# A change to a kernel

A Trainium2 kernel in raw Bass. Each change is traced through the code before it is run; then its result is given, and at the end why.

## The inputs

From the reference program:

~~~python
D_MODEL = 1024
BATCH = 1
SEQ = 512
DEPTH = 1
CHUNK = 64
QBLK = 128
N_MIXERS = 4
N_MEM = 256
ATT_HEADS = 16
ATT_HD = D_MODEL // ATT_HEADS
ML_HEADS = 4
ML_DK = D_MODEL // 2 // ML_HEADS
ML_DV = D_MODEL // ML_HEADS
GLA_HEADS = 4
GLA_DK = D_MODEL // 2 // GLA_HEADS
GLA_DV = D_MODEL // GLA_HEADS
GLA_RANK = 16
GLA_TAU = 16.0
XA_HEADS = 4
XA_HD = D_MODEL // XA_HEADS
D_FF = 2816
CONV_W = 3
DN_ALPHA = (2.0 * DEPTH) ** 0.25
DN_BETA = (8.0 * DEPTH) ** -0.25
LN_EPS = 1e-5
RMS_EPS = 1e-6
FOX_F_BIAS = 2.0
ML_F_BIAS = 3.0
SB_IN = 3 * D_MODEL
FOX_IN = 3 * D_MODEL + ATT_HEADS
ML_WIDTHS = [ML_HEADS * ML_DK, ML_HEADS * ML_DK, ML_HEADS * ML_DV, ML_HEADS * ML_DV, ML_HEADS, ML_HEADS]
GLA_WIDTHS = [GLA_HEADS * GLA_DK, GLA_HEADS * GLA_DK, GLA_HEADS * GLA_DV, GLA_HEADS * GLA_DV, GLA_RANK]
F32 = jnp.float32
DEPTH_2 = 2
N_A = DEPTH_2 // 2
N_B = DEPTH_2 - N_A
EPS = 1e-6
D_FF_2 = ((8 * D_MODEL + 3 * 256 - 1) // (3 * 256)) * 256
SSM_EXPAND = 2
CONV_W_2 = 4
def setup_inputs(seed=0):
    out = dict(first_inputs(seed))
    for name, value in second_inputs(seed + 1).items():
        if name != "x":
            out[name + "_2"] = value
    return out
def setup_inputs(seed=0):
    import zlib
    import numpy as np
    out = dict(_drawn_inputs(seed))
    spreads = {}
    factors = {'ffn_conv_b': 3.667, 'cmp_pos_k_2': 7.18}
    for name, (base, spread) in spreads.items():
        noise = np.random.default_rng([zlib.crc32(name.encode()), seed]).standard_normal(out[name].shape)
        drawn = base * np.exp(spread * noise) if base else spread * noise
        out[name] = __import__('jax').numpy.asarray(drawn.astype(out[name].dtype))
    for name, factor in factors.items():
        out[name] = (out[name] * factor).astype(out[name].dtype)
    return out
~~~

## The kernel

This version passes the check below. Parts that the changes do not touch are left out, as marked.

~~~python
from contextlib import ExitStack, contextmanager
import numpy as np
import concourse.bass as bass
from concourse import mybir
F32 = mybir.dt.float32
F32R = mybir.dt.float32r
BF16 = mybir.dt.bfloat16
ALU = mybir.AluOpType
ACT = mybir.ActivationFunctionType
AX = mybir.AxisListType
P = 128
SEQ, D = 512, 1024
# ... lines 13 to 21 left out
HD, ROT = 64, 16
KV, QG = 4, 4
N_CMP, CMP = 31, 32
# ... lines 25 to 28 left out
class Turns:
# ... lines 30 to 40 left out
    def loop(self, eng, count, steps):
        before = dict(self.seen)
        self.step = {s.name: n for s, n in steps.items()}
# ... lines 44 to 47 left out
        grown = {k: v - before.get(k, 0) for k, v in self.seen.items() if v != before.get(k, 0)}
        assert grown == {k: v for k, v in self.step.items() if v}, f"a turn waits for {grown}, given {self.step}"
        for k, v in grown.items():
# ... lines 51 to 127 left out
def build(nc, a, out):
# ... lines 129 to 149 left out
    ident_b = place("ident_b", [P, P], BF16)
    strict_b = place("strict_b", [P, P], BF16)
    causal_b = place("causal_b", [P, P], BF16)
# ... lines 153 to 253 left out
    pn = place("pn", [P, 2, CAUSAL], at=o)
    late = [place(f"pn_late{b}", [P, CAUSAL], at=WHI + 8192 + 16384 * b) for b in range(2)]
    turned_even = place("turned_even", [P, CAUSAL], at=o + 2 * CAUSAL * 4); o += 16384
    kv8 = place("kv8", [P, 8, SEQ], at=o)
    q_u = place("q_u", [P, KC, SEQ], at=o)
    q_st = place("q_st", [P, QG, SEQ], F32R, at=o)
    v_st = place("v_st", [P, TB, 2, HD], at=o + 8192)
    turned_odd = place("turned_odd", [P, CAUSAL], at=o + 10240)
    o += 16384
    kdup_h = place("kdup_h", [P, 2 * KV, SEQ], F32R, at=o); o += 16384
    kcp = place("kcp", [P, 2, 16, KV * N_CMP], at=o)
    kdup_l = place("kdup_l", [P, 2 * KV, SEQ], F32R, at=o); o += 16384
    v_all = place("v_all", [P, TB, 2 * KV * HD], at=o)
    o += 16384
    rot_t = place("rot_t", [P, 2, 2, SEQ], at=o)
    pc = place("pc", [P, TB, 4 * QG, CMP], at=o)
    vb_g = place("vb_g", [P, QG * HD], at=o + 4096); o += 8192
    select = place("select", [P, 5, P], at=o); o += 2560
    hid_v = place("hid_v", [P, 2, KV, QG, CMP], at=o)
    vbd = place("vbd", [P, KV, QG * HD], at=o); o += 4096
    gates = place("gates", [P, TB, 48], at=COLS)
    nst = place("nst", [P, 4, 4, TB], at=o); o += 256
    assert o <= arena_end, (o, arena_end)
    kcph = [place(f"kcph{w}", [P, 16, KV * N_CMP], F32R, at=ARENA + 16384 * w) for w in range(2)]
    kcpl = place("kcpl", [P, 2, 16, KV * N_CMP], F32R, at=ARENA + 49152)
    rotary = place("rotary", [P, 2, SEQ], at=WIDE)
    rotary_q = place("rotary_q", [P, 2, SEQ], at=ARENA)
    rot_q = place("rot_q", [P, 2, 2, SEQ], at=ARENA + 4096)
    w_gate_h = place("w_gate_h", [P, KC, 48], F32R, at=WIDE)
    w_gate_l = place("w_gate_l", [P, KC, 48], F32R, at=WIDE + 1536)
    gates_t = place("gates_t", [P, SEQ], at=WIDE + 3072)
    pct = place("pct", [P, KV, SEQ], at=WIDE)
    hid_k = place("hid_k", [P, 2, KV, CMP], at=WIDE + 4096)
    hid_rows = place("hid_rows", [P, 2, 256], at=ARENA + 14336)
    w2v = place("w2v", [P, 2, HD], at=WIDE + 5120)
    w_gate = place("w_gate", [P, KC, 48], at=WIDE + 4096)
    cmp_mask = place("cmp_mask", [P, TB * CMP + QG], at=WIDE + 6144)
    w2k = place("w2k", [P, 2, 2, HD], at=WIDE + 7168)
    cst2 = place("cst2", [P, 4, TB * 4 * QG], at=WIDE + 7168)
    kcmp = place("kcmp", [P, KV, CMP], at=SUFFIX)
    SCORE_BANK = (4, 2, 0, 2)
# ... lines 295 to 300 stand in the diff
        return (turned_odd if n % 2 else turned_even)[:, off:off + w]
    ROUNDS = ([(0, t) for t in range(4)], [(1, 1), (1, 2), (1, 3), (3, 3)], [(2, 2), (2, 3)])
    ROUND_STRIPS = ((0,), (1, 3), (2,))
    S_STRIPS = {0: 0, 1: 512, 3: 896, 2: 1024}
    ps = ctx.enter_context(nc.psum_tensor("ps", [P, 8, 512], F32))
    raw_full = [sem("raw_full0"), sem("raw_full1")]
    hi_ready = sem("hi_ready")
    unit_ready = sem("unit_ready")
    marks = sem("marks")
    bank_free = sem("bank_free")
    params = sem("params")
    mem_in = sem("mem_in")
    ident_in = sem("ident_in")
    x_loaded = [sem(f"x_loaded{t}") for t in range(TB)]
    h_loaded = sem("h_loaded")
    first_w = sem("first_w")
    first_hi = sem("first_hi")
    first_ready = sem("first_ready")
    x_hi = sem("x_hi")
    x_lo = sem("x_lo")
    gb_in = sem("gb_in")
    turned = sem("turned")
    shaped = sem("shaped")
    turned_hi = sem("turned_hi")
    turned_free = sem("turned_free")
    set_up = sem("set_up")
    dve_step = sem("dve_step")
    act_step = sem("act_step")
    h_sum = sem("h_sum")
    norm_moments = sem("norm_moments")
    norm_root = sem("norm_root")
    moments = sem("moments")
    rstd_ready = sem("rstd_ready")
    h_ready = sem("h_ready")
    evac_hi = sem("evac_hi")
    sp_summed = sem("sp_summed")
    sp_hi = sem("sp_hi")
    sp_lo = sem("sp_lo")
    own_half = sem("own_half")
    z_ready = sem("z_ready")
    capped = sem("capped")
# ... lines 342 to 426 left out
    n_scores = sem("n_scores")
    n_max = sem("n_max")
    n_exps = sem("n_exps")
# ... lines 430 to 433 left out
    n_odd = sem("n_odd")
# ... lines 435 to 457 left out
    def feature_units(w, c0):
        v = w.rearrange("(k p) c -> p k c", p=P)
        return lambda i: v[:, :, bass.ds(c0 + 256 * i, 256)]
# ... lines 461 to 472 left out
    def token_units(w, c0, k0, nk):
        v = w.rearrange("(k p) c -> p k c", p=P)
        return lambda i: v[:, k0:k0 + nk, bass.ds(c0 + 512 * i, 512)]
    UNITS = (((0, 0),), ((1, 0),), ((0, 1), (0, 3)), ((1, 1), (1, 3)), ((0, 2), (1, 2)))
# ... lines 477 to 482 left out
    W_OFF = {0: 0, 1: 512, 3: 896, 2: 1024}
    def keys_of(sb):
        return SEQ - P * sb
    D_OFF = {0: 0, 1: 512, 3: 896, 2: 1024}
    def decay_strip(slot, kb):
        bank, c0 = [(3 * slot, 0), (3 * slot + 1, 0), (3 * slot + 2, 0), (3 * slot + 1, 384)][kb]
        return bank, c0, D_OFF[kb], SEQ - P * kb
    HEAD_PAIRS = SSM_H // 2
    ROW_USERS = []
    for pair in range(HEAD_PAIRS):
        if pair == 0:
            ROW_USERS.append(("cb", 0))
        elif pair % 4 == 3 and pair // 4 + 1 < SSM_G:
# ... lines 496 to 501 left out
    def _(sp_q):
        turns = Turns()
# ... lines 504 to 511 left out
        def feature_loads(pairs, w, c0):
            with turns.loop(sp_q, pairs, {unit_ready: 2}) as i:
                for u in range(2):
                    load(feature_units(w, c0)(2 * i + u))
        def token_loads(halves, w, c0, kc=KC):
            units = -(-kc // 4)
            with turns.loop(sp_q, halves, {unit_ready: units}) as i:
                for u in range(units):
                    k0, nk = unit_chunks(kc, u)
                    load(token_units(w, c0, k0, nk)(i), n=nk * 512)
# ... lines 522 to 541 left out
        def program():
# ... lines 543 to 579 left out
            def query_loads(g, pair):
                for side in range(2):
                    for part, x in enumerate((acth, actl)):
                        sp_q.dma_start(q_st[HD * part:HD * part + HD, 2 * pair + side, :].bitcast(F32),
# ... lines 584 to 587 left out
            with turns.loop(sp_q, KV - 1, {n_scores: 32}) as g:
                for pair in range(2):
                    sp_q.wait_ge(n_scores, turns(n_scores, 16))
# ... lines 591 to 601 left out
    def _(pe):
        turns = Turns()
        def product3(o, lh, ll, rh, rl, start, stop):
            nc.tensor.matmul(o, ll, rh, start=start, stop=False, skip_group_check=True)
            nc.tensor.matmul(o, lh, rl, start=False, stop=False, skip_group_check=True)
            return nc.tensor.matmul(o, lh, rh, start=False, stop=stop, skip_group_check=True)
# ... lines 608 to 625 left out
        def turn_block(t, ready, factors=None):
            if ready is not None:
                pe.wait_ge(ready, turns(ready))
            for j in range(2):
                pe.wait_ge(turned_free, turns(turned_free))
                bank = 4 + (2 * t + j) % 4
                for c in range(4):
# ... lines 633 to 636 left out
                    else:
                        last = nc.tensor.matmul(o, x, factors[:, t, :], start=c == 0, stop=True,
                                                skip_group_check=True)
# ... lines 640 to 667 left out
        def first_pair(before, turn, free=bank_free):
# ... lines 669 to 763 left out
        def stick_breaking():
            def score(bank, pair, hd, sb, start):
                half, c0 = slice(HD * hd, HD * hd + HD), unit_cols(hd, sb)
                return nc.tensor.matmul(ps[:, bank, c0:c0 + keys_of(sb)], k_t[half, pair, P * sb:P * sb + P],
                                        q_t[half, pair, P * sb:SEQ], start=start, stop=False,
                                        skip_group_check=True)
            def mask(bank, hd, sb):
                c0 = unit_cols(hd, sb)
                return nc.tensor.matmul(ps[:, bank, c0:c0 + P], ident_b[:], strict_b[:], start=False, stop=False,
                                        skip_group_check=True)
# ... lines 774 to 827 left out
            def sums(pair, bank, members):
                low = sp_l[pair % 3]
                for part in (sp_h[:, pair % 2, :], low):
                    for hd, sb in members:
                        c0, n = unit_cols(hd, sb), keys_of(sb)
                        for j in range(sb, min(sb + 2, TB)):
                            nj, off = keys_of(j), pair_cols(hd, j)
                            last = nc.tensor.matmul(ps[:, bank, c0 + n - nj:c0 + n],
                                                    (neg_suffix if j == sb else neg_before)[:], part[:, off:off + nj],
                                                    start=False, stop=part is low and j == min(sb + 1, TB - 1),
                                                    skip_group_check=True)
# ... lines 839 to 869 left out
            def values(pair):
                pe.wait_ge(o_free, 2 + pair)
                pe.wait_ge(w_ready, 5 * pair + 5)
                for sb in range(TB):
                    for hd in range(2):
                        half, c0 = slice(HD * hd, HD * hd + HD), P * pair + HD * hd
                        last = nc.tensor.matmul(ps[half, 7, P * sb:SEQ], v_s[:, sb, c0:c0 + HD],
                                                wts[hd][:, W_OFF[sb]:W_OFF[sb] + keys_of(sb)], start=sb == 0,
                                                stop=sb == TB - 1, skip_group_check=True)
# ... lines 879 to 891 left out
        def head_scores(hd):
            if hd == 0:
                pe.wait_ge(turned_free, turns.seen["turned_free"] + 4)
            for t in range(TB):
# ... lines 896 to 901 left out
                for c in range(2):
                    last = nc.tensor.matmul(ps[:, bank, MEM * (t % 2):MEM * (t % 2) + MEM],
                                            qx[:, 2 * hd + c, P * t:P * t + P], kx[:, 2 * hd + c, :],
                                            start=t % 2 == 0 and c == 0, stop=c == 1, skip_group_check=True)
# ... lines 906 to 1003 left out
        def duplicates(first):
            for n in range(first, first + KV):
# ... lines 1006 to 1039 left out
        def compressed_heads():
# ... lines 1041 to 1043 left out
            for g in range(KV):
                for c in range(2):
                    last = nc.tensor.matmul(ps[:, 5, HD * g:HD * g + HD],
                                            hid_v[:, c, g, :, :], w2v[:, c, :],
                                            start=g == 0 and c == 0, stop=c == 1, skip_group_check=True)
            last.then_inc(cmp_ready, 1)
        def gate_products():
            pe.wait_ge(gate_lo, 1)
            for k in range(KC):
                last = product3(ps[0:48, 4, :], w_gate_h[:, k, :], w_gate_l[:, k, :], acth[:, k, :], actl[:, k, :],
                                k == 0, k == KC - 1)
            last.then_inc(gates_raw, 1)
        def gates_turn():
            pe.wait_ge(gates_kept, 1)
            for t in range(TB):
                last = nc.tensor.transpose(ps[:, 5, 48 * t:48 * t + 48], gates_t[0:48, P * t:P * t + P],
                                           ident[0:48, 0:48])
            last.then_inc(gates_turned, 1)
        def compressed_weights(part):
            if part == 0:
                pe.wait_ge(cmp_kept, 1)
            else:
                pe.wait_ge(c_args, 1)
            for c in range(4):
                if part:
                    pe.wait_ge(bank_free, turns.seen["bank_free"] + c + 1)
                for side in range(2):
                    half = slice(HD * side, HD * side + HD)
                    for tb in range(TB):
                        c0 = CMP * (4 * tb + c)
                        last = nc.tensor.matmul(ps[:, 6 + side, c0:c0 + CMP],
                                                q_u[half, 4 * part + c, P * tb:P * tb + P],
                                                kcmp[half, 2 * part + c // 2, :],
                                                start=tb == 0 and c == 0, stop=True, skip_group_check=True)
            last.then_inc(c_scores, 1)
        def turn_compressed(part):
            pe.wait_ge(c_probs, part + 1)
            for g in (2 * part, 2 * part + 1):
                for tb in range(TB):
                    last = nc.tensor.transpose(ps[:, 4 + g, P * tb:P * tb + P], pc[:, tb, QG * g:QG * g + QG, :],
                                               ident[:])
                last.then_inc(c_turned, 1)
# ... lines 1086 to 1100 stand in the diff
                    m, off = SEQ - P * sb, S_STRIPS[sb]
                    for side in range(2):
                        half = slice(HD * (1 - side), HD * (2 - side))
                        nc.tensor.matmul(ps[half, 6 + pair, P * sb:SEQ], v_st[:, sb, w, :],
                                         turned_strips(n + side, off, m), start=w == 0 and sb == 0, stop=False,
                                         skip_group_check=True)
            def copied(job, r):
                sem, count, step = (n_odd, job + 1, 8) if r == 1 else (n_hi, 2 * job + 1 + r // 2, 16)
                before = turns.seen.get(sem.name, 0) + count
                pe.wait_ge(sem, before if turns.turn is None else turns.turn * step + before)
            def pair_outputs(pair, g):
                nc.tensor.matmul(ps[:, 6 + pair, :], vb_g[:, P * pair:P * pair + P], pct[:, g, :], start=False,
                                 stop=True, skip_group_check=True).then_inc(n_outs, 1)
            def group(g, final):
                for n in range(2 * QG):
                    if n + 2 == QG:
                        pe.wait_ge(q_in[1], turns(q_in[1], 64))
                    if n + 2 < 2 * QG:
                        job_scores(n + 2, g)
                    elif not final:
                        if n + 2 == 2 * QG:
                            pe.wait_ge(q_in[0], turns(q_in[0], 64))
                        job_scores(n + 2 - 2 * QG, g + 1)
                    if n == 2:
                        pe.wait_ge(v_in, turns(v_in, 2))
                        pe.wait_ge(n_taken, turns(n_taken))
                    if n == QG + 2:
                        pe.wait_ge(n_taken, turns(n_taken))
                    for r, blocks in enumerate(ROUNDS):
                        if n and n % 2 == 0:
                            copied(n - 1, r)
# ... lines 1132 to 1146 stand in the diff
                    copied(2 * QG - 1, r)
                    head_outputs(2 * QG - 2, ROUND_STRIPS[r])
                pair_outputs(1, g)
                turns.seen["n_hi"] = turns.seen.get("n_hi", 0) + 4 * QG
                turns.seen["n_odd"] = turns.seen.get("n_odd", 0) + 2 * QG
            pe.wait_ge(q_in[0], turns(q_in[0], 64))
            job_scores(0, 0, True)
            turn_compressed(1)
            job_scores(1, 0)
            with turns.loop(pe, KV - 1, {q_in[0]: 64, q_in[1]: 64, v_in: 2, n_exps: 32, n_scaled: 32, n_hi: 16,
                                         n_odd: 8, n_taken: 2}) as g:
                group(g, False)
            group(KV - 1, True)
            pe.wait_ge(n_taken, PAIRS0 + 2 * KV)
        def turn_chunks():
            for j in range(4):
                pe.wait_ge(convolved, turns(convolved))
                pe.wait_ge(tok_free, turns(tok_free))
                for t in range(TB):
                    last = nc.tensor.transpose(ps[:, 4 + j, P * t:P * t + P], conv4[:, j, P * t:P * t + P], ident[:])
                last.then_inc(tok_turned, 1)
        def gates_and_sums():
            pe.wait_ge(wdt_lo, 1)
            pe.wait_ge(tok_free, turns.seen["tok_free"] + 4)
            for k in range(KC):
                last = product3(ps[0:SSM_H, 4, :], wdt_h[:, k, :], wdt_l[:, k, :], acth[:, k, :], actl[:, k, :],
                                k == 0, k == KC - 1)
            last.then_inc(dt_raw, 1)
            banks_out(conv_done)
            banks_out()
            feature_turn(acth, actl)
            pe.wait_ge(dt_kept, 1)
            for t in range(TB):
                last = nc.tensor.transpose(ps[:, 6, SSM_H * t:SSM_H * t + SSM_H], dt_t[0:SSM_H, P * t:P * t + P],
                                           ident[0:SSM_H, 0:SSM_H])
            last.then_inc(dt_turned, 1)
            feature_turn(acth, actl)
            pe.wait_ge(dta_ready, 1)
            upper, ones = causal6[:, 0:P], causal6[:, P:2 * P]
            for t in range(TB):
                o = ps[:, 5, SSM_H * t:SSM_H * t + SSM_H]
                if t % 2:
                    nc.tensor.matmul(o, ones, dta[:, t - 1, :], start=True, stop=False, skip_group_check=True)
                nc.tensor.matmul(o, upper, dta[:, t, :], start=t % 2 == 0, stop=True, skip_group_check=True)
            for t in range(2):
                last = nc.tensor.matmul(ps[:, 5, P:P + SSM_H], ones, dta[:, t, :], start=t == 0, stop=t == 1,
                                        skip_group_check=True)
# ... lines 1194 to 1208 left out
        def group_products(g):
            n = ROW_USERS.index(("cb", g))
            row_slot_free(n)
            for kb in (0, 1, 3, 2):
                bank, c0, _, w = decay_strip(n % 2, kb)
                last = nc.tensor.matmul(ps[:, bank, c0:c0 + w], bct[:, g, P * kb:P * kb + P],
                                        bct[:, 4 + g, P * kb:SEQ], start=kb != 3, stop=True, skip_group_check=True)
            last.then_inc(cb_ready, 1)
        def head_rows(hd):
            n = ROW_USERS.index(("head", hd))
            row_slot_free(n)
            for kb in (0, 1, 3, 2):
                bank, c0, _, w = decay_strip(n % 2, kb)
                nc.tensor.matmul(ps[:, bank, c0:c0 + w], pick[:, hd:hd + 1].to_broadcast([P, P]), acs_t[:, P * kb:SEQ],
                                 start=kb != 3, stop=False, skip_group_check=True)
            for kb, twice in ((0, 1), (1, 2), (2, 1)):
                bank, c0, _, w = decay_strip(n % 2, kb)
                blocks = ps[:, bank, :].rearrange("p (b c) -> p b c", c=P)[:, 0:1 + 3 * (twice - 1):3, :]
                last = nc.tensor.matmul(blocks, causal_b[:], ident_b[:].unsqueeze(1).to_broadcast([P, twice, P]),
                                        start=False, stop=True, skip_group_check=True)
            last.then_inc(acs_rows, 1)
        def pair_output(pair):
# ... lines 1231 to 1236 left out
            for kb in range(TB):
                for part in range(2):
                    for side in range(2):
                        hd, half = 2 * pair + side, slice(HD * side, HD * side + HD)
                        x = tok[:, g, kb, HD * (hd % HPG):HD * (hd % HPG) + HD]
                        off, n = D_OFF[kb], SEQ - P * kb
                        if part == 0:
                            nc.tensor.matmul(ps[half, bank, P * kb:SEQ], xdt[:, pair % 2, kb, half], decay[:, hd % 4, off:off + n],
                                             start=kb == 0, stop=False, skip_group_check=True)
                        else:
                            last = nc.tensor.matmul(ps[half, bank, P * kb:P * kb + P], x, skip[:, pair % 2, side, :],
                                                    start=False, stop=kb == TB - 1, skip_group_check=True)
            last.then_inc(pair_y, 1)
        def sum_squares(c):
# ... lines 1251 to 1253 left out
            nc.tensor.matmul(ps[:, 7, :], share[:], sq[:, c % 2, :], start=c % 4 == 0, stop=c % 4 == 3,
                             skip_group_check=True).then_inc(squares_in, 1)
# ... lines 1256 to 1379 left out
    def _(act):
        turns = Turns()
# ... lines 1382 to 1477 left out
        def stick_breaking():
            PARTS = (slice(0, 1024), slice(1024, PAIR_COLS))
            EARLY_PARTS = (slice(0, 1024), slice(1024, 2048), slice(2048, PAIR_COLS))
            def early_exponentials(parts):
                for n in parts:
                    c = EARLY_PARTS[n]
                    act.wait_ge(capped, n + 1)
                    nc.scalar.activation(sp[0][:, c], sp[0][:, c], ACT.Exp).then_inc(act_step, 1)
# ... lines 1486 to 1490 left out
            def exponentials(pair, n):
                x = sp[pair % 3][:, PARTS[n]]
                act.wait_ge(capped, STRIP_PARTS + 2 * (pair - 1) + n + 1)
                nc.scalar.activation(x, x, ACT.Exp).then_inc(act_step, 1)
# ... lines 1495 to 1498 left out
            def weights(pair, u):
# ... lines 1500 to 1502 left out
                if u < 4:
                    off = W_OFF[UNITS[u][0][1]]
                    last = nc.scalar.activation(wts[u % 2][:, off:off + 512], ps[:, bank, :], ACT.Exp)
                else:
                    for hd in range(2):
                        last = nc.scalar.activation(wts[hd][:, W_OFF[2]:W_OFF[2] + 256],
                                                    ps[:, bank, 256 * hd:256 * hd + 256], ACT.Exp)
# ... lines 1510 to 1552 left out
        def exps(hd):
# ... lines 1554 to 1556 left out
            for t in range(TB):
                nc.scalar.activation(px[:, hd % 2, t, :],
                                     ps[:, SCORE_BANK[hd] + t // 2, MEM * (t % 2):MEM * (t % 2) + MEM], ACT.Exp,
# ... lines 1560 to 1615 left out
        def branch_blocks(kc, home, squares, last=False, following=None):
            units = -(-kc // 4)
            part, _ = home
# ... lines 1619 to 1627 left out
            for t in range(TB):
                act.wait_ge(marks, turns(marks))
                nc.scalar.activation(part(t, 0), in_chunks(ps[:, t, :]), ACT.Copy).then_inc(branch_out, 1)
            split(1)
            for t in range(TB):
                act.wait_ge(branch_out, FREE0 + turns(branch_out))
                half_square(0, t, part(t, 0))
# ... lines 1635 to 1663 left out
        def gated_ffn(layer, last=False, following=None):
# ... lines 1665 to 1677 left out
        def conv_pairs(pairs, first, to_tokens):
            with turns.loop(act, pairs, PAIR | {conv_done: 4, tok_turned: 4 * to_tokens}) as i:
                for u in range(2):
                    for j in range(2):
                        b = 2 * u + j
                        act.wait_ge(marks, turns(marks))
                        c = 4 * i + (first + b)
# ... lines 1685 to 1699 left out
        def mamba():
# ... lines 1701 to 1712 left out
            nc.scalar.activation(heads[:, 1, :], heads[:, 1, :], ACT.Exp).then_inc(a_ready, 1)
# ... lines 1714 to 1716 left out
            for i in range(4):
                for u in range(2):
# ... lines 1719 to 1723 left out
                    if (i, u) == (1, 0):
                        act.wait_ge(dt_cap, 1)
                        nc.scalar.activation(dt_e[:], dt_e[:], ACT.Exp).then_inc(act_step, 1)
# ... lines 1727 to 1731 left out
        def scan():
            def group_copies(g):
# ... lines 1734 to 1737 left out
                for kb, w in ((0, 512), (1, 512), (2, 256)):
                    bank, c0, off, _ = decay_strip(n % 2, kb)
                    last = nc.scalar.activation(cbm[:, g % 2, off:off + w], ps[:, bank, c0:c0 + w], ACT.Copy)
                last.then_inc(cb_out, 1)
            def head_decay(hd):
# ... lines 1743 to 1746 left out
                for kb in range(TB):
                    bank, c0, off, w = decay_strip(n % 2, kb)
                    last = nc.scalar.activation(decay[:, hd % 4, off:off + w], ps[:, bank, c0:c0 + w], ACT.Exp,
# ... lines 1750 to 1756 left out
            def root(g):
# ... lines 1758 to 1762 left out
                nc.scalar.activation(group_rstd[:], group_rstd[:], ACT.Exp, scale=-0.5).then_inc(group_root, 1)
# ... lines 1764 to 1774 left out
            for step in range(HEAD_PAIRS + 7):
                if step < HEAD_PAIRS:
                    if step == 0:
                        group_copies(0)
                    elif ("cb", step // 4 + 1) in SLOT_OF and step % 4 == 3:
# ... lines 1780 to 1788 left out
        def rotated_out(dst, banks, first=0):
            for b in range(first, first + banks):
# ... lines 1791 to 1818 left out
                split(1)
            hidden_columns(1)
        def query_copies(pair, behind):
            for b in range(4):
                act.wait_ge(marks, turns(marks))
                nc.scalar.activation(q_u[:, 4 * pair + b, :], ps[:, b, :], ACT.Copy, scale=0.125).then_inc(bank_free, 1)
                if b % 2 and (pair, b) != (1, 3):
                    split(b // 2)
                behind(b)
        def compressed_exps(part):
            act.wait_ge(c_args, part + 1)
            x = pc[:, :, 8 * part:8 * part + 8, :]
            nc.scalar.activation(x, x, ACT.Exp).then_inc(c_exps, 1)
        def gate_weights(b):
            if b == 0:
                act.dma_start(rotary_q[:], a["c_rotary"].rearrange("p (n c) -> p n c", n=2)).then_inc(rotary_in, 16)
                act.wait_ge(cmp_kept, 1)
                act.dma_start(w_gate[:], a["nsa_w_q_2"][0].rearrange("(k p) c -> p k c", p=P)[:, :, D:]) \
                    .then_inc(gate_w, 16)
            if b == 1:
                act.wait_ge(gate_w, 16)
                nc.scalar.activation(w_gate_h[:], w_gate[:], ACT.Copy).then_inc(gate_hi, 1)
                compressed_exps(0)
            if b == 2:
                act.wait_ge(gates_raw, 1)
                act.wait_ge(gate_lo, 1)
                nc.scalar.activation(gates_t[0:48, :], ps[0:48, 4, :], ACT.Copy).then_inc(gates_kept, 1)
            if b == 3:
                act.wait_ge(gates_turned, 1)
                nc.scalar.activation(gates[:], ps[:, 5, 0:48 * TB].rearrange("p (t c) -> p t c", t=TB), ACT.Sigmoid) \
                    .then_inc(gates_ready, 1)
        def rotated_queries(first):
            for c in (first, first + 1):
                act.wait_ge(rot_ready, turns(rot_ready))
                nc.scalar.activation(acth[:, c, :], ps[:, c % 4, :], ACT.Copy).then_inc(rot_hi, 1)
        def turned_weights(part):
            for g in (2 * part, 2 * part + 1):
                act.wait_ge(c_turned, g + 1)
                nc.scalar.activation(pct[:, g, :], ps[:, 4 + g, :], ACT.Copy).then_inc(c_copied, 1)
        def nsa_attention():
            def job_exps(n, strips=tuple(T_STRIPS)):
                for tb in strips:
# ... lines 1861 to 1867 stand in the diff
                strips = tuple(T_STRIPS)
                for n in range(2 * QG):
                    more = n + 2 < 2 * QG or not final
                    if more:
                        job_exps((n + 2) % (2 * QG), strips[:3])
                    for r, blocks in enumerate(ROUNDS):
                        if r == 1 and more:
                            job_exps((n + 2) % (2 * QG), strips[3:])
                        rounds = turns(n_turned)
                        if r == 1:
# ... lines 1878 to 1884 stand in the diff
                        pair = int(n > QG)
                        nc.scalar.activation(acth[:, 2 * g + pair, :], ps[:, 6 + pair, :], ACT.Copy) \
                            .then_inc(n_out_hi, 1)
            job_exps(0)
            turned_weights(1)
            job_exps(1)
            with turns.loop(act, KV - 1, {n_max: 32, n_turned: 24, n_outs: 2}) as g:
                group(g, False)
            group(KV - 1, True)
        act.dma_start(ident[:], a["c_ident"]).then_inc(ident_in, 16)
        act.wait_ge(pool_step, 2)
        nc.scalar.activation(small[:, 63:64], neg_half[:, 0:1], ACT.Copy)
        act.wait_ge(first_w, 16)
        nc.scalar.activation(whi[:, 0, 0:1024], raw[:, 0, 0:1024], ACT.Copy).then_inc(first_hi, 1)
        for k in range(KC):
            if k == 4:
                act.wait_ge(raw_full[0], turns(raw_full[0], 16))
                nc.scalar.activation(whi[:, 0, 1024:2048], raw[:, 0, 1024:2048], ACT.Copy).then_inc(hi_ready, 1)
            act.wait_ge(x_loaded[k // 2], 16)
            nc.scalar.activation(acth[:, k, :], xt[:, k, :], ACT.Copy).then_inc(x_hi, 1)
        split(1)
        for u in range(2):
            for j in range(2):
                act.wait_ge(marks, turns(marks))
                nc.scalar.activation(q_t[:, 2 * u + j, :], ps[:, 2 * u + j, :], ACT.Copy, scale=0.125) \
                    .then_inc(bank_free, 1)
            split(u)
            if u == 0:
                act.wait_ge(turned, turns(turned))
                nc.scalar.activation(cols[:], ps[:, 4, :], ACT.Copy).then_inc(turned_hi, 1)
                turns(turned_free)
            else:
                act.wait_ge(c_in, 16)
                nc.scalar.activation(c_row[:], c_row[:], ACT.Silu).then_inc(c_ready, 1)
        feature_copies(1, q_t[:, 4:8, :], 0.125)
        feature_copies(2, k_t)
        token_splits(1)
        stick_breaking()
        load_gb(0)
        feature_copies(1, kx, n=MEM)
        feature_copies(1, kx[:, 4:8, :], n=MEM)
# ... lines 1926 to 1967 left out
        gated_ffn(1, last=True)
    @block.vector
    def _(dve):
        turns = Turns()
# ... lines 1972 to 1977 left out
        def mod_units(first, count):
            if first == 0 and count:
                dve.wait_ge(mod_done, turns(mod_done))
            for b in range(first, first + count):
# ... lines 1982 to 2091 left out
        def stick_breaking():
# ... lines 2093 to 2127 left out
            def sum_blocks(pair):
                by_head = lambda a, b: sp[pair % 3][:, a:b].rearrange("p (h n) -> p h n", h=2)
                first, middle, third = by_head(0, 1024), by_head(1024, 2048), by_head(2048, 2560)
# ... lines 2131 to 2134 left out
                nc.vector.tensor_tensor(first[:, :, P:4 * P], first[:, :, P:4 * P], middle[:, :, 0:3 * P], ALU.add) \
# ... lines 2136 to 2164 left out
        def maxima(hd):
            b = 4 * (hd % 2)
            for k in range(2):
                dve.wait_ge(scores, 2 * hd + k + 1)
                last = nc.vector.tensor_reduce(small[:, 16 + b + 2 * k:18 + b + 2 * k],
                                               ps[:, SCORE_BANK[hd] + k, :].rearrange("p (t m) -> p t m", t=2),
                                               AX.X, ALU.max)
# ... lines 2172 to 2211 left out
        def conv_pairs_of_ffn(pairs, first, mods):
            with turns.loop(dve, pairs, {hi_ready: 2, taps: 4, dve_step: 4, gated: 2, evac_hi: 2,
                                         conv_done: 4, marks: 4} | mod_steps(mods)) as turn:
                i = turn + first if first else turn
# ... lines 2216 to 2253 left out
        def branch_norm(gate, kc, home, low_block=None):
            units = -(-kc // 4)
            part, row = home
            def whole(t):
                dve.wait_ge(squared, turns(squared))
                nc.vector.tensor_tensor(part(t, 1), in_chunks(ps[:, t, :]), in_chunks(gb[:, 0, 512:1024]),
# ... lines 2260 to 2273 left out
            for t in range(TB):
                dve.wait_ge(squared, turns(squared))
                stored(nc.vector.tensor_tensor(part(t, 0), part(t, 0), in_chunks(gb[:, 0, 0:512]), ALU.mult))
# ... lines 2277 to 2290 left out
        def gated_pairs(pairs, first, mods=0, col=0):
            with turns.loop(dve, pairs, {hi_ready: 2, gated: 2, evac_hi: 2, marks: 4} | mod_steps(mods)) as turn:
                i = turn + first if first else turn
# ... lines 2294 to 2319 left out
        def conv_pairs(pairs, first):
            with turns.loop(dve, pairs, {hi_ready: 2, taps: 4, dve_step: 8, marks: 4}) as i:
                turns(marks, 4)
                for u in range(2):
                    for tap, shift in ((2, 1), (1, 2), (0, 3)):
                        for j in range(2):
# ... lines 2326 to 2329 left out
                            last = nc.vector.scalar_tensor_tensor(
                                out=x, in0=ps[:, b, 0:SEQ - shift],
                                scalar=cols[:, bass.ds(C_SCW + 24 * tap + 4 * i + (first + b), 1)], in1=x,
# ... lines 2333 to 2424 left out
        def duplicates(first):
            dve.wait_ge(nsa_in, 16 * NSA_PARAMS)
            for n in range(first, first + KV):
# ... lines 2428 to 2455 left out
            dve.wait_ge(cmp_ready, 1)
            nc.vector.tensor_copy(kcmp[:], ps[:, 4, 0:P].rearrange("p (g c) -> p g c", g=KV))
            same = cmp_mask[:, TB * CMP:].unsqueeze(2).to_broadcast([P, QG, HD])
            for g in range(KV):
                last = nc.vector.tensor_tensor(vbd[:, g, :].rearrange("p (h d) -> p h d", h=QG),
                                               ps[:, 5:6, HD * g:HD * g + HD].to_broadcast([P, QG, HD]), same, ALU.mult)
            last.then_inc(cmp_kept, 1)
            split(0)
            turns(marks, 8)
        def heads_of(part):
            heads = slice(8 * part, 8 * part + 8)
            stat = lambda n: cst2[:, n, :].rearrange("p (t h) -> p t h", t=TB)[:, :, heads]
            wide = lambda n: stat(n).unsqueeze(3).to_broadcast([P, TB, 8, CMP])
            return heads, pc[:, :, heads, :], stat, wide
        def compressed_maxima(part):
            heads, x, stat, wide = heads_of(part)
            dve.wait_ge(c_scores, part + 1)
            mask = cmp_mask[:, 0:TB * CMP].rearrange("p (t c) -> p t c", t=TB).unsqueeze(2)
            for side in range(2):
                last = nc.vector.tensor_tensor(
                    x.rearrange("p t (pair side) c -> p side t pair c", side=2)[:, side],
                    ps[:, 6 + side, :].rearrange("p (t pair c) -> p t pair c", t=TB, pair=4),
                    mask.to_broadcast([P, TB, 4, CMP]), ALU.add)
            stored(last)
            stored(nc.vector.tensor_reduce(stat(0), x, AX.X, ALU.max))
            stored(nc.vector.tensor_scalar(stat(0), stat(0), -1.0e20, None, ALU.max))
        def compressed_shift(part):
            heads, x, stat, wide = heads_of(part)
            nc.vector.tensor_tensor(x, x, wide(0), ALU.subtract).then_inc(c_args, 1)
        def compressed_sums(part):
            heads, x, stat, wide = heads_of(part)
            dve.wait_ge(c_exps, part + 1)
            stored(nc.vector.tensor_reduce(stat(1), x, AX.X, ALU.add))
            stored(nc.vector.tensor_scalar(stat(1), stat(1), 0.5, None, ALU.max))
            stored(nc.vector.reciprocal(stat(2), stat(1)))
        def compressed_probs(part):
            heads, x, stat, wide = heads_of(part)
            dve.wait_ge(gates_ready, 1)
            gate = gates[:].rearrange("p t (h branch) -> p branch t h", branch=3)
            stored(nc.vector.tensor_tensor(stat(3), stat(2), gate[:, 0][:, :, heads], ALU.mult))
            nc.vector.tensor_tensor(x, x, wide(3), ALU.mult).then_inc(c_probs, 1)
# ... lines 2497 to 2503 stand in the diff
                dve.wait_ge(n_exps, turns(n_exps, 4))
                stored(nc.vector.reciprocal(nst[:, s, 2, :], nst[:, s, 1, :]))
                nc.vector.tensor_tensor(nst[:, s, 3, :].unsqueeze(2), nst[:, s, 2, :].unsqueeze(2),
                                        gates[:, :, bass.ds(12 * g + (3 * query_head(n) + 1 + n // 2 % 2), 1)],
                                        ALU.mult) \
                    .then_inc(n_fac, 1)
            def group(g, final):
                for n in range(2 * QG):
                    if n + 2 < 2 * QG or not final:
                        for tb in T_STRIPS:
# ... lines 2514 to 2520 stand in the diff
                        factors(n + 2 - 2 * QG, g + 1)
                    if n in (QG, 2 * QG - 1):
                        pair = int(n > QG)
                        dve.wait_ge(n_out_hi, turns(n_out_hi))
                        lo_part(actl[:, 2 * g + pair, :], ps[:, 6 + pair, :], acth[:, 2 * g + pair, :]) \
                            .then_inc(n_taken, 1)
            for n in range(2):
                for tb in T_STRIPS:
                    maximum(n, tb)
                factors(n, 0)
            with turns.loop(dve, KV - 1, {dve_step: 8, n_scores: 32, n_turned: 24, n_exps: 32, n_out_hi: 2}) as g:
                group(g, False)
            group(KV - 1, True)
        def make_diag(gate):
            last = nc.vector.tensor_tensor(gate_diag[:], ident[:].unsqueeze(1).to_broadcast([P, KC, P]),
                                           modv[:, gate:gate + KC].unsqueeze(2).to_broadcast([P, KC, P]), ALU.mult)
            return last.then_inc(diag_ready, 1)
        dve.sem_inc(bank_free, FREE0)
        dve.sem_inc(h_sum, FREE0)
        dve.sem_inc(conv_done, FREE0)
        dve.sem_inc(branch_out, FREE0)
        dve.sem_inc(tok_free, 4)
        dve.sem_inc(hid_value, HID0)
        dve.sem_inc(n_taken, PAIRS0)
        dve.sem_inc(mod_acc, MODS)
        dve.sem_inc(mod_done, 1)
        dve.sem_inc(turned_free, 4)
        dve.sem_inc(o_free, 2)
        dve.sem_inc(unit_ready, SLOTS)
        dve.wait_ge(ident_in, 16)
        nc.vector.tensor_copy(ident_b[:], ident[:]).then_inc(set_up, 1)
        dve.wait_ge(first_hi, 1)
        lo_part(wlo[:, 0, 0:1024], raw[:, 0, 0:1024], whi[:, 0, 0:1024]).then_inc(first_ready, 1)
        for k in range(KC):
            if k == 4:
                dve.wait_ge(hi_ready, turns(hi_ready))
                lo_part(wlo[:, 0, 1024:2048], raw[:, 0, 1024:2048], whi[:, 0, 1024:2048]).then_inc(unit_ready, 1)
            dve.wait_ge(x_hi, k + 1)
            lo_part(actl[:, k, :], xt[:, k, :], acth[:, k, :]).then_inc(x_lo, 1)
        split(1)
# ... lines 2561 to 2646 left out
    def _(pool):
        turns = Turns()
# ... lines 2649 to 2679 left out
        def mod_loads(turns_, units, w, first):
            v = w.rearrange("(c p) k -> p c k", p=P)
            with turns.loop(pool, turns_, {mod_acc: units}) as i:
                for u in range(units):
                    pool.wait_ge(mod_acc, turns(mod_acc))
                    pool.dma_start(mraw[:, u % 2, :, :], v[:, bass.ds(2 * units * i + 2 * (first + u), 2), :]) \
                        .then_inc(mod_raw[u % 2], 16)
        def scan():
            pool.wait_ge(heads_in, 48)
            pool.wait_ge(acs_lo, 1)
            for pair in range(HEAD_PAIRS):
# ... lines 2691 to 2696 left out
                c0 = P * (pair % 4)
                nc.gpsimd.tensor_tensor(xdt[:, pair % 2, :, :].rearrange("p t (h d) -> p t h d", h=2),
                                        tok[:, pair // 4, :, c0:c0 + P].rearrange("p t (h d) -> p t h d", h=2),
# ... lines 2700 to 2709 left out
        nc.gpsimd.memset(causal_b[:], 0.0).then_inc(pool_step, 1)
        pool.wait_ge(pool_step, turns(pool_step))
        nc.gpsimd.affine_select(out=causal_b[:], in_=causal_b[:], pattern=[[-1, P]], compare_op=ALU.is_ge, fill=NEG,
# ... lines 2713 to 2759 left out
        with turns.loop(pool, KV, {n_taken: 2, v_in: 2, n_fac: 8}) as g:
            for n in range(2 * QG):
                pool.wait_ge(n_fac, turns(n_fac))
                strip = probabilities(n, T_STRIPS[0], P)
                nc.gpsimd.tensor_tensor(strip, strip, nst[:, n % 4, 3, 0:1].to_broadcast([P, P]), ALU.mult) \
                    .then_inc(n_scaled, 1)
                for tb in range(1, TB):
                    strip = probabilities(n, T_STRIPS[tb], P * tb + P)
                    nc.gpsimd.tensor_scalar(strip, strip, nst[:, n % 4, 3, tb:tb + 1], 1.0, ALU.mult, ALU.mult) \
# ... lines 2769 to 2786 left out
def kernel(**inputs):
# ... lines 2788 to 2796 left out
    for name, array in given.items():
# ... lines 2798 to 2804 left out
~~~

## The check

Each version is built for the chip and then run in the instruction-level simulator with its race detector on. The run must end, and the outputs must be finite and agree with the reference within bounds. A version can fail by a data race, a semaphore race, a deadlock, NaN or inf, wrong values, a read of memory that it has not written, or a refusal by the build. The simulator fills memory that was never written with NaN and refuses most reads of bytes that still belong to an earlier tile. The race detector takes semaphore waits and drains, with what follows from them, as order. Queue order serves between TensorE's matmuls and transposes, except in the row-tile case below; on another engine it does not order a compute instruction's write after an earlier compute instruction's read, whatever the distance. It also counts as data races, when nothing orders them, two engines on one PSUM bank and 32-partition quadrant, reads included; two matmuls from different row tiles of one tiling mode into one bank and quadrant; and two Pool instructions in which different Q7 cores both read or both write the same 16 partitions, the cores being counted from each operand's start partition. A wait on an engine's compute instruction covers its earlier compute instructions. Most reads of SBUF or PSUM bytes last written under another tensor's name are refused, padding included.

## Change 1, to the kernel above

~~~diff
--- before.py
+++ after.py
@@ -295,6 +295,8 @@
     T_STRIPS = {3: 0, 2: 512, 0: 896, 1: 1024}
     def probabilities(n, off, w):
         return pn[:, n % 4, off:off + w] if n % 4 < 2 else late[n % 4 - 2][:, off:off + w]
+    SCORES = {3: (3, 0), 2: (2, 0), 0: (2, 384), 1: (1, 0)}
+    TURNED = (4, 5, 0)
     def query_head(n):
         return 2 * (n // 4) + 1 - n % 2
     def turned_strips(n, off, w):
@@ -1086,15 +1088,15 @@
         def nsa_attention():
             def job_scores(n, g, first=False):
                 hd, w = query_head(n), n // 2 % 2
-                for tb in T_STRIPS:
-                    if not first:
-                        pe.wait_ge(n_exps, turns(n_exps))
+                for tb, (bank, c0) in SCORES.items():
+                    if not first and tb:
+                        pe.wait_ge(n_exps, turns(n_exps, 2 if tb == 2 else 1))
                     for part, k in enumerate((kdup_l, kdup_h)):
-                        nc.tensor.matmul(ps[:, tb, 0:P * tb + P], q_st[:, hd, P * tb:P * tb + P],
-                                         k[:, KV * w + g, 0:P * tb + P], start=part == 0, stop=False,
+                        nc.tensor.matmul(ps[:, bank, c0:c0 + P * tb + P], q_st[:, hd, P * tb:P * tb + P],
+                                         k[:, KV * w + g, 0:P * tb + P], start=part == 0 and tb > 0, stop=False,
                                          skip_group_check=True)
-                    nc.tensor.matmul(ps[:, tb, P * tb:P * tb + P], ident_b[:], causal_b[:], start=False, stop=True,
-                                     skip_group_check=True).then_inc(n_scores, 1)
+                    nc.tensor.matmul(ps[:, bank, c0 + P * tb:c0 + P * tb + P], ident_b[:], causal_b[:], start=False,
+                                     stop=True, skip_group_check=True).then_inc(n_scores, 1)
             def head_outputs(n, strips):
                 pair, w = n // 4, n // 2 % 2
                 for sb in strips:
@@ -1132,15 +1134,13 @@
                             head_outputs(n - 2, ROUND_STRIPS[r])
                         if n == QG and r == 2:
                             pair_outputs(0, g)
-                        if r == 2:
-                            copied(n, 0)
-                        elif n:
-                            copied(n - 1, r + 1)
+                        if n:
+                            copied(n - 1, r)
                         for b, (sb, tb) in enumerate(blocks):
                             off = T_STRIPS[tb] + P * sb
                             if r == 0:
                                 pe.wait_ge(n_scaled, turns(n_scaled))
-                            last = nc.tensor.transpose(ps[:, 4 + (3 * n + r) % 2, P * b:P * b + P],
+                            last = nc.tensor.transpose(ps[:, TURNED[r], P * b:P * b + P],
                                                        probabilities(n, off, P), ident[:])
                         last.then_inc(n_turned, 1)
                 for r in range(3):
@@ -1861,7 +1861,8 @@
                     off = T_STRIPS[tb]
                     act.wait_ge(n_max, turns(n_max))
                     w = P * tb + P
-                    nc.scalar.activation(probabilities(n, off, w), ps[:, tb, 0:w], ACT.Exp,
+                    bank, c0 = SCORES[tb]
+                    nc.scalar.activation(probabilities(n, off, w), ps[:, bank, c0:c0 + w], ACT.Exp,
                                          bias=nst[:, n % 4, 0, tb:tb + 1],
                                          accum_out=nst[:, n % 4, 1, tb:tb + 1]).then_inc(n_exps, 1)
             def group(g, final):
@@ -1878,7 +1879,7 @@
                             continue
                         act.wait_ge(n_turned, rounds)
                         w = P * len(blocks)
-                        nc.scalar.activation(turned_strips(n, 512 * r, w), ps[:, 4 + (3 * n + r) % 2, 0:w],
+                        nc.scalar.activation(turned_strips(n, 512 * r, w), ps[:, TURNED[r], 0:w],
                                              ACT.Copy).then_inc(n_hi, 1)
                     if n in (QG, 2 * QG - 1):
                         act.wait_ge(n_outs, turns(n_outs))
@@ -2497,7 +2498,8 @@
         def nsa_attention():
             def maximum(n, tb):
                 dve.wait_ge(n_scores, turns(n_scores))
-                nc.vector.tensor_reduce(nst[:, n % 4, 0, tb:tb + 1], ps[:, tb, 0:P * tb + P], AX.X, ALU.max,
+                bank, c0 = SCORES[tb]
+                nc.vector.tensor_reduce(nst[:, n % 4, 0, tb:tb + 1], ps[:, bank, c0:c0 + P * tb + P], AX.X, ALU.max,
                                         negate=True).then_inc(n_max, 1)
             def factors(n, g):
                 s = n % 4
@@ -2514,7 +2516,7 @@
                             maximum(n + 2, tb)
                     dve.wait_ge(n_turned, turns(n_turned, 2))
                     turns(n_turned)
-                    nc.vector.tensor_copy(turned_strips(n, 512, 512), ps[:, 4 + (3 * n + 1) % 2, :]).then_inc(n_odd, 1)
+                    nc.vector.tensor_copy(turned_strips(n, 512, 512), ps[:, TURNED[1], :]).then_inc(n_odd, 1)
                     if n + 2 < 2 * QG:
                         factors(n + 2, g)
                     elif not final:
~~~

### Trace

1. The hunks, in order.
- H1 adds `SCORES = {3: (3, 0), 2: (2, 0), 0: (2, 384), 1: (1, 0)}` and `TURNED = (4, 5, 0)`.
- H2, PE `job_scores`: strip tb goes to `ps[:, bank, c0:...]`; the `n_exps` wait is skipped for tb 0 and counts 2 for tb 2; `start` is false for tb 0.
- H3, PE `group`: the wait before round r becomes `copied(n - 1, r)`; transposes go to bank `TURNED[r]`.
- H4, ScalarE `job_exps` reads `ps[:, bank, c0:c0 + w]`.
- H5, ScalarE copies rounds 0 and 2 from banks 4 and 0.
- H6, VectorE `maximum` reads `ps[:, bank, c0:...]`.
- H7, VectorE copies round 1 from bank 5.

2. Layout. tb 3: bank 3, columns 0..511. tb 2: bank 2, columns 0..383. tb 0: bank 2, columns 384..511. tb 1: bank 1, columns 0..255. Every output lies inside one bank. The dict order 3, 2, 0, 1 equals the order of `T_STRIPS`, so the k-th `n_scores` increment still names the strip that VectorE reads k-th. Bank 0 holds only round 2, two blocks, columns 0..255. All operands are fp32 PSUM read by ScalarE or VectorE, which is legal.

3. Written-bits in bank 2. Does tb 0 without `start` add onto old scores? The tb 2 matmul with `part == 0` has `start` true. The Trainium skill, "PSUM — Partial Sum Buffer", states that such a matmul clears the bits of the whole bank on the quadrants it writes, here all four, and that a later matmul without the flag overwrites where the bit is clear. tb 2 sets bits on columns 0..383 only. So tb 0's `kdup_l` product overwrites columns 384..511, and `kdup_h` and the mask add. The values are right in every job, since tb 2 always precedes tb 0.

4. `n_exps` counts on PE. Each job gives four increments in the order tb 3, 2, 0, 1. `job_scores(0, 0, True)` waits for none. `job_scores(1, 0)` waits 1 before tb 3, 3 before tb 2, nothing before tb 0, 4 before tb 1. Value 1 is job 0's exp of bank 3; value 3 covers both of its exps in bank 2; value 4 is its exp of bank 1. Job 2 waits 5, 7, 8; job 31 waits 121, 123, 124. The sum per job is 1 + 2 + 1 = 4, eight jobs a turn give 32, which matches `n_exps: 32`. The earlier job's maxima precede its exps through `act.wait_ge(n_max, turns(n_max))`. Overwriting across jobs is ordered.

5. Bank 2 within one job, TensorE against VectorE. PE issues three tb 2 matmuls, the last with `.then_inc(n_scores, 1)`, making `n_scores` 2 in job 0. It then issues three tb 0 matmuls into `ps[:, 2, 384:512]` with no wait, because `if not first and tb:` is false for tb 0. VectorE runs `maximum(0, 3)` at `n_scores >= 1` and then `maximum(0, 2)` at `n_scores >= 2`, reading `ps[:, 2, 0:384]`. What orders that read against the tb 0 writes? The read would follow them only with `n_scores >= 3`, and its wait is 2. The writes would follow the read only if PE waited on `n_max` or on this job's `n_exps` 2; the printed body of `job_scores` has no such wait. Both accesses cover 128 partitions of bank 2. The check counts two engines on one bank and quadrant as a race, and the Trainium skill, "PSUM — Partial Sum Buffer", states that disjoint columns collide too. This is an unordered pair in job 0, and again in each job j, where the read waits 4j + 2 and the writes end at 4j + 3.

6. Bank 2, TensorE against ScalarE. The exp of tb 2 waits `n_max >= 2`, which implies only `n_scores >= 2`. It reads `ps[:, 2, 0:384]` with no order against the tb 0 writes, a second pair of the same kind.

7. Bank 2, ScalarE against VectorE. After `maximum(0, 2)` raises `n_max` to 2, ScalarE may read columns 0..383. VectorE goes on to `maximum(0, 0)`, waits `n_scores >= 3` and reads columns 384..511. It has no wait on `n_exps` before `factors`, which comes after all four maxima. Two reads by two engines on one bank and quadrant count as a race under the check, so this is a third pair.

8. Transposed banks. Round r of job n now reuses the bank of round r of job n - 1. `copied(job, r)` waits `n_odd >= job + 1` for r = 1, and `n_hi >= 2 * job + 1 + r // 2` otherwise. For n = 1: r 0 waits `n_hi` 1 (job 0's copy of bank 4), r 1 waits `n_odd` 1 (bank 5), r 2 waits `n_hi` 2 (bank 0). For n = 7: `n_hi` 13, `n_odd` 7, `n_hi` 14, all job 6's copies. For n = 0 of a later group, the tail loop's `copied(2 * QG - 1, r)` has waited for `n_hi` 15, 16 and `n_odd` 8 of the turn before. Each bank has one reading engine, so these reuses are ordered.

9. Removed waits: `copied(n, 0)` at r = 2 and `copied(n - 1, r + 1)` at r = 0, 1. Do `head_outputs(n - 2, ...)` lose order? They keep `copied(n - 1, r)` under `if n and n % 2 == 0`, and a wait on job n - 1's copy covers job n - 2's copy on the same engine. The overwrite of `pn` by later exps depends on the transposes, not on these waits. The new waits name earlier copies than the old ones, so no cycle is added.

10. First use of banks 0, 4 and 5 in group 0. Bank 0's first transpose, job 0 round 2, follows `n_scaled`, hence `n_fac`, `n_exps` 4 and ScalarE's earlier reads of `ps[:, c % 4, :]` in `rotated_queries`, provided that call precedes; the call order is left out. The first tb 0 write moves to bank 2, which tb 2 writes just before under the same waits. `turn_compressed(1)` uses banks 6 and 7 and is untouched.

11. Weighing. Values, counts and the transposed banks close in steps 3, 4, 8 and 9. Steps 5 to 7 show unordered accesses to bank 2 that no printed wait closes, and they follow from semaphore values, so they hold on every schedule. The first met is the job 0 pair of tb 0's matmuls into `ps[:, 2, 384:512]` and `maximum(0, 2)` reading `ps[:, 2, 0:384]`. The run is expected to fail with a PSUM bank conflict reported as a data race.

Verdict before the run: it fails with a data race (chance of passing: 3 in 100).

### Result

The version failed with a data race.

~~~text
PsumBankConflict: PSUM bank conflict (core 0): DVE READ(ps) and the earlier PE WRITE(ps) both use PSUM bank 2, partitions 0-31, and nothing orders them: the earlier instruction is PE instruction #8723 and engine DVE is only synchronized with PE instructions through #8720.
Prior Instruction I-8220 :  PE Matmult out=[dt.float32@ps_set+1408:[[4096, 128], [1, 128]]] in=[dt.bfloat16@causal_b_58_set:[[128, 128], [1, 128]], dt.bfloat16@ident_b_56_set:[[128, 128], [1, 128]]] start_tensor_calc=False stop_tensor_calc=True tile_size=(128, 128) tile_position=(0, 0)  update:S[n_scores]++1
Current Instruction I-14753 : DVE TensorReduce wait:S[n_scores]>=2 out=[dt.float32@nst_158_set+2:[[64, 128], [1, 1]]] in=[dt.float32@ps_set+1024:[[4096, 128], [1, 384]]] op=AluOpType.max axis=AxisListType.X negate=True  update:S[n_max]++1
~~~

## Trying a fix

Step 5 found this: the current instruction is `maximum(0, 2)`, waiting `n_scores` >= 2 on bank 2; PE #8723 is the tb 0 mask matmul at 1408 = 1024 + 384, and #8720 the tb 2 mask. Steps 6 and 7 need the matching `n_max` wait.

~~~diff
--- before.py
+++ after.py
@@ -1860,5 +1860,6 @@
                 for tb in strips:
                     off = T_STRIPS[tb]
-                    act.wait_ge(n_max, turns(n_max))
+                    if tb:
+                        act.wait_ge(n_max, turns(n_max, 2 if tb == 2 else 1))
                     w = P * tb + P
                     bank, c0 = SCORES[tb]
@@ -2498,5 +2499,6 @@
         def nsa_attention():
             def maximum(n, tb):
-                dve.wait_ge(n_scores, turns(n_scores))
+                if tb:
+                    dve.wait_ge(n_scores, turns(n_scores, 2 if tb == 2 else 1))
                 bank, c0 = SCORES[tb]
                 nc.vector.tensor_reduce(nst[:, n % 4, 0, tb:tb + 1], ps[:, bank, c0:c0 + P * tb + P], AX.X, ALU.max,
~~~

VectorE now enters bank 2 after both strips are written, and ScalarE after both maxima; PE already waits for both exps. Each job still counts 1 + 2 + 1 = 4, hence 32 a turn. PE issues tb 0 right after tb 2 without a wait, so the later waits close no cycle. What remains is a second fault in left-out lines, such as an earlier reader of bank 0. Chance of passing: 88 in 100.

The patched version passed the check.

The pass confirms that the two waits, tried together, leave no unordered access that the check reports; neither was run alone, and the patched version was not run on a chip. It cures the fault and keeps `SCORES` and `TURNED`, giving up only same-job overlap in bank 2. "Steps 6 and 7 need the matching `n_max` wait" is half true: VectorE's longer `n_scores` wait already closes step 6's pair, so only step 7's needs it.

## Why change 1 failed

The rule is the check's and the Trainium skill's, "PSUM — Partial Sum Buffer": two engines must be ordered per bank and quadrant, disjoint columns and reads included. Before the change each strip had its own bank, `ps[:, tb, ...]`, so one count per strip was enough. That page reports the collision error and wrong reads on trn2 when such accesses overlap, so a chip is exposed too (not run).

The trace in hindsight. Step 5 decided it. The pairs of steps 6 and 7 were not reached by the run; the patched version has neither, since VectorE counts both strips before it reads bank 2 and ScalarE waits two `n_max` counts at tb 2. Step 10 rested on a left-out call order for bank 0; the patched version keeps `TURNED = (4, 5, 0)` and the `copied(n - 1, r)` waits, and its pass settles the transposed banks of steps 8 to 10 for the check only.

To carry over. When a change packs two matmul outputs into one PSUM bank and quadrant, check that each read by another engine is ordered against every write there, either by a wait count that covers the write or by a wait on PE that puts the write after the read. Check also that ScalarE and VectorE reads there are ordered against each other. Both hold even where the columns are disjoint.
